# A change to a kernel

A Trainium2 kernel in raw Bass. Each change is traced through the code before it is run; then its result is given, and at the end why.

## The inputs

From the reference program:

~~~python
D_MODEL = 1024
BATCH = 1
SEQ = 512
DEPTH = 1
HEAD_DIM = 64
A_Q_HEADS = 6
A_KV_HEADS = 2
A_GROUPS = A_Q_HEADS // A_KV_HEADS
B_Q_HEADS = 6
B_KV_HEADS = 2
B_GROUPS = B_Q_HEADS // B_KV_HEADS
M_HEADS = 4
N_MEM = 256
GRID_W = 64
Q_BLOCK = 128
WINDOW = 128
ROPE_THETA = 10000.0
N_BRANCHES = 3
N_EXPERTS = 32
TOP_K = 4
D_EXPERT = D_MODEL
SWIGLU_ALPHA = 1.702
SWIGLU_LIMIT = 7.0
MOE_BLOCK = 128
EPS = 1e-6
A_Q = A_Q_HEADS * HEAD_DIM
A_KV = A_KV_HEADS * HEAD_DIM
B_Q = B_Q_HEADS * HEAD_DIM
B_KV = B_KV_HEADS * HEAD_DIM
M_Q = M_HEADS * HEAD_DIM
GATE_W = N_BRANCHES * D_MODEL
IN_WIDTH = A_Q + 2 * A_KV + B_Q + 2 * B_KV + M_Q + GATE_W
kernel_name = "hybrid_gated_gqa_window_memory_moe_encoder"
_drawn_inputs = setup_inputs
def setup_inputs(seed: int = 0) -> dict:
    key = jax.random.key(seed)
    ks = jax.random.split(key, 24)
    f32 = jnp.float32
    w = lambda k, shape, fan_in: jax.random.normal(k, shape, f32) * fan_in ** -0.5
    gain = lambda k, shape: 1.0 + 0.02 * jax.random.normal(k, shape, f32)
    small = lambda k, shape, sc: sc * jax.random.normal(k, shape, f32)
    L = DEPTH
    return {
        "x": jax.random.normal(ks[0], (BATCH, SEQ, D_MODEL), f32),
        "mem": jax.random.normal(ks[1], (BATCH, N_MEM, D_MODEL), f32),
        "norm_mix": gain(ks[2], (L, D_MODEL)),
        "w_in": w(ks[3], (L, D_MODEL, IN_WIDTH), D_MODEL),
        "q_norm_a": gain(ks[4], (L, HEAD_DIM)),
        "k_norm_a": gain(ks[5], (L, HEAD_DIM)),
        "sink_b": small(ks[6], (L, B_Q_HEADS), 0.5),
        "norm_mem": gain(ks[7], (L, D_MODEL)),
        "w_mem_kv": w(ks[8], (L, D_MODEL, 2 * M_Q), D_MODEL),
        "w_branch_a": w(ks[9], (L, A_Q, D_MODEL), A_Q),
        "w_branch_b": w(ks[10], (L, B_Q, D_MODEL), B_Q),
        "w_branch_m": w(ks[11], (L, M_Q, D_MODEL), M_Q),
        "w_out": w(ks[12], (L, D_MODEL, D_MODEL), D_MODEL),
        "norm_ffn": gain(ks[13], (L, D_MODEL)),
        "w_router": w(ks[14], (L, D_MODEL, N_EXPERTS), D_MODEL),
        "b_router": small(ks[15], (L, N_EXPERTS), 0.01),
        "w_gate_up": w(ks[16], (L, N_EXPERTS, D_MODEL, 2 * D_EXPERT), D_MODEL),
        "b_gate_up": small(ks[17], (L, N_EXPERTS, 2 * D_EXPERT), 0.02),
        "w_down": w(ks[18], (L, N_EXPERTS, D_EXPERT, D_MODEL), D_EXPERT),
        "b_down": small(ks[19], (L, N_EXPERTS, D_MODEL), 0.02),
        "norm_final": gain(ks[20], (D_MODEL,)),
    }
def setup_inputs(seed=0):
    import zlib
    import numpy as np
    out = dict(_drawn_inputs(seed))
    spreads = {}
    factors = {'norm_mix': 3.018,
     'q_norm_a': 6.422,
     'k_norm_a': 7.023,
     'sink_b': 61.576,
     'norm_mem': 5.471,
     'b_gate_up': 18.361,
     'b_down': 21.312,
     'norm_final': 8.678,
     'norm_ffn': 4.428,
     'b_router': 6.634}
    for name, (base, spread) in spreads.items():
        noise = np.random.default_rng([zlib.crc32(name.encode()), seed]).standard_normal(out[name].shape)
        drawn = base * np.exp(spread * noise) if base else spread * noise
        out[name] = __import__('jax').numpy.asarray(drawn.astype(out[name].dtype))
    for name, factor in factors.items():
        out[name] = (out[name] * factor).astype(out[name].dtype)
    return out
~~~

## The kernel

This version passes the check below. Parts that the changes do not touch are left out, as marked.

~~~python
from contextlib import ExitStack
import numpy as np
import concourse.bass as bass
from concourse import mybir
ALU = mybir.AluOpType
ACT = mybir.ActivationFunctionType
AX_X = mybir.AxisListType.X
F32 = mybir.dt.float32
F32R = mybir.dt.float32r
BF16 = mybir.dt.bfloat16
I32 = mybir.dt.int32
U32 = mybir.dt.uint32
P = 128
D = 1024
SEQ = 512
TB = SEQ // P
KD = D // P
N_MEM = 256
MB = N_MEM // P
HD = 64
N_Q = 6
GROUPS = 3
M_HEADS = 4
GRID_W = 64
EPS = 1e-6
SCALE = HD ** -0.5
MASKED = -1e30
N_EXP = 32
TOP_K = 4
ALPHA = 1.702
LIMIT = 7.0
SLOTS = 96
MAX_JOBS = (SEQ * TOP_K + N_EXP * (SLOTS - 1)) // SLOTS + 1
MOST_BLOCKS = -(-SEQ // SLOTS)
MIN_PAIRS = SEQ * TOP_K // SLOTS // 2
NJ = MAX_JOBS + MAX_JOBS % 2 + 1
CHOICES = TB * TOP_K
LIMIT_SIG = LIMIT * ALPHA
QA, KA, VA = 0, 384, 512
QB, KB, VB = 640, 1024, 1152
QM, GATES = 1280, 1536
COLS = 512
UNIT = KD * COLS
W_ROPE = 4 * TB * HD
def constants():
    pos = np.arange(SEQ, dtype=np.int32)
    def cos_sin(p, d):
        inv = np.float32(10000.0) ** (-np.arange(0, d, 2, dtype=np.float32) / np.float32(d))
        ang = p.astype(np.float32)[:, None] * inv[None, :].astype(np.float32)
        c, s = np.cos(ang), np.sin(ang)
        return np.concatenate([c, c], 1), np.concatenate([-s, s], 1)
# ... lines 52 to 63 left out
    before = (p[:, None] < p[None, :]).astype(np.float32)
# ... lines 65 to 70 left out
    def __init__(self, eng, sem, start=0):
        self.eng, self.sem, self.n = eng, sem, start
    def inc(self, ins):
        ins.then_inc(self.sem, 1)
        self.n += 1
    def link(self, ins):
        self.inc(ins)
        self.eng.wait_ge(self.sem, self.n)
def encoder_kernel(nc, x, mem, norm_mix, w_in, q_norm_a, k_norm_a, sink_b, norm_mem, w_mem_kv,
# ... lines 80 to 82 left out
    with ctx:
        KIB = 1024
        base = -(-nc.sbuf_base // 32) * 32
        ctx.enter_context(nc.sbuf_tensor("whole_sbuf", [P, (nc.sbuf_usable_end - base - 64) // 4], F32))
        def sb(name, shape, dt, at):
            return nc.alloc_sbuf_tensor_at(name, shape, dt, offset=base + at)
        def sem(name):
            return ctx.enter_context(nc.semaphore(name))
# ... lines 91 to 126 left out
        def small(name, shape, dt):
            nonlocal at
            t = sb(name, shape, dt, at)
            size = int(np.prod(shape[1:])) * (2 if dt == BF16 else 4)
            at += -(-size // 32) * 32
            return t
# ... lines 133 to 162 left out
        before = small("before", [P, P], F32)
# ... lines 164 to 194 left out
        A_AT = (96, 104, 64, 72, 80, 88, 32, 40, 48, 56, 144, 152)
# ... lines 196 to 203 left out
        sg_sb = sb("sg_sb", [SLOTS, D], F32, 180 * KIB)
        act_sb = sb("act_sb", [SLOTS, D], F32, 184 * KIB)
        y_sb = sb("y_sb", [SLOTS, D], F32, 188 * KIB)
# ... lines 207 to 229 left out
        ps = ctx.enter_context(nc.psum_tensor("ps", [P, 8, 512], F32))
        h2_rows = nc.dram_tensor("h2_rows", (SEQ + SLOTS, D), F32).ap()
        x_rows = nc.dram_tensor("x_rows", (SEQ + SLOTS, D), F32).ap()
# ... lines 233 to 261 left out
        gemm_ps = sem("gemm_ps")
# ... lines 263 to 323 left out
        under_limit = sem("under_limit")
        sg_ready = sem("sg_ready")
        l_ready = sem("l_ready")
        gs_ready = sem("gs_ready")
        act_ready = sem("act_ready")
# ... lines 329 to 346 left out
        def kview(t, k, n):
            return t[:, 0:k * n].rearrange("p (k n) -> p k n", k=k)
# ... lines 349 to 365 left out
        UNITS = 18
        BANK = [0 if u == 3 else 4 * (u % 2) for u in range(18)]
        UNIT_K = [KD] * 4 + [KD, 3, KD, 3, KD, 2] * 2 + [KD, KD]
        UNIT_TB = [TB, TB, TB, MB] + [TB] * 14
        GEMMS = [0]
# ... lines 371 to 376 left out
        def halves(u):
            mid = (UNIT_K[u] + 1) // 2
            return ((0, mid), (mid, UNIT_K[u]))
        def split_high(act, u, parts=(0, 1)):
            if u >= 2:
                act.wait_ge(gemm_ps, GEMMS[u - 1])
            for n in parts:
                a, b = halves(u)[n]
                act.wait_ge(*((first_in, 16) if u == a == 0 else (raw_in[u % 2], RAW_BASE[u])))
                nc.scalar.activation(wh[u % 2][:, a * COLS:b * COLS], raw[u % 2][:, a * COLS:b * COLS],
                                     ACT.Copy).then_inc(wh_done, 1)
        def split_low(dve, u, parts=(0, 1)):
            for n in parts:
                a, b = halves(u)[n]
                dve.wait_ge(wh_done, 2 * u + n + 1)
                nc.vector.tensor_tensor(wl[u % 2][:, a * COLS:b * COLS], raw[u % 2][:, a * COLS:b * COLS],
                                        wh[u % 2][:, a * COLS:b * COLS].bitcast(F32), ALU.subtract).then_inc(wl_done, 1)
        HEADS = [("a", GROUPS * g + j, g, j) for g in range(2) for j in range(GROUPS)]
        HEADS += [("m", m // 2 + GROUPS * (m % 2), m % 2, 6 + m // 2) for m in range(M_HEADS)]
        HEADS += [("b", GROUPS * g + j, g, GROUPS + j) for g in range(2) for j in range(GROUPS)]
        NH = len(HEADS)
        FIRST = {n: "amb".index(HEADS[n][0]) for n in range(NH) if n == 0 or HEADS[n][0] != HEADS[n - 1][0]}
        FIRST_B = M_HEADS + N_Q
        WIDTH = {"m": N_MEM, "a": SEQ, "b": 3 * P}
        PAIRS = (GROUPS, M_HEADS // 2, GROUPS)
        PREP_BANKS = [0, 4, 7, 11]
        PREP_LOW = [0, 4, 7, 11]
        PREP_HIGH = [0, 3, 5, 8]
        def window(qb):
            lo, hi = max(qb - 1, 0), min(qb + 2, TB)
            return lo, hi, lo - (qb - 1)
        wgu = w_gate_up[0].rearrange("e (k p) n -> e p k n", p=P)
        wdn = w_down[0].rearrange("e (k p) n -> e p k n", p=P)
        DN_PARTS = KD // 2
        PARTS, A_SLOTS, H_SLOTS = KD + DN_PARTS, 12, 8
        H_LEAD, LOW_LEAD = 8, 7
        W1, G1 = 2 * UNITS, GEMMS[UNITS]
        def value(i, per_pair, plus):
            return i * (2 * per_pair) + plus
        def stream(b, p):
            return KD + b * PARTS + p
        def wait_raw(eng, i, m):
            eng.wait_ge(part_in[m % A_SLOTS], i * 32 + 16 * (m // A_SLOTS + 1))
        def wait_high(eng, i, m):
            eng.wait_ge(wh_done, i * (2 * PARTS) + (W1 + m + 1))
        def wait_low(eng, i, m):
            eng.wait_ge(wl_done, i * (2 * PARTS) + (W1 + m + 1))
        def wait_part(eng, i, m):
            eng.wait_ge(gemm_ps, i * (2 * PARTS) + (G1 + m + 1))
# ... lines 426 to 431 left out
            def load_unit(u):
                if u >= 2:
                    sp.wait_ge(wl_done, 2 * (u - 1))
                for dst, src in unit_parts(u):
                    sp.dma_start(dst, src).then_inc(raw_in[u % 2], 16)
# ... lines 437 to 463 left out
            def load_gu(e, m, k):
                sp.dma_start(a_w[m % A_SLOTS][:], wgu[e, :, k, :]).then_inc(part_in[m % A_SLOTS], 16)
            def load_dn(e, m, q):
                sp.dma_start(a_w[m % A_SLOTS][:].rearrange("p (k n) -> p k n", k=2), wdn[e, :, 2 * q:2 * q + 2, :]).then_inc(part_in[m % A_SLOTS], 16)
# ... lines 468 to 514 left out
        def _(act):
# ... lines 516 to 536 left out
            def take_mem():
                for q in range(KD // 2):
                    act.wait_ge(tr_ps, KD + q + 1)
                    for k in (2 * q, 2 * q + 1):
                        ins = nc.scalar.activation(mem_hi[:, k, :], ps[:, 4 + q, (k % 2) * N_MEM:(k % 2 + 1) * N_MEM], ACT.Identity,
                                                   scale=gains[:, KD + k:KD + k + 1])
                    ins.then_inc(h_hi_done, 1)
            def take_proj(u, pieces, row=0):
                for t in range(UNIT_TB[u]):
                    if u == 0 and t == 2:
                        take_mem()
                    act.wait_ge(gemm_ps, GEMMS[u] + t + 1)
                    for dst, a, b in pieces(t):
                        src, n = ps[:, BANK[u] + t, a:b], b - a
                        if n == N_Q * HD:
                            dst = dst.rearrange("p (j g d) -> p g j d", g=2, d=HD)
                            src = src.rearrange("p (g j d) -> p g j d", g=2, d=HD)
                        ins = nc.scalar.activation(dst, src, ACT.Copy, scale=row_rstd[:, row + t:row + t + 1])
                    ins.then_inc(proj_done, 1)
# ... lines 556 to 563 left out
            def prepare(b):
                for j in range(PAIRS[b]):
                    act.wait_ge(qk_ps, PREP_BANKS[b] + j + 1)
                    nc.scalar.activation(q_t[0:HD, j, :], ps[0:HD, 4 + j, :], ACT.Copy).then_inc(qk_low, 1)
                act.wait_ge(qk_ps, PREP_BANKS[b + 1])
                nc.scalar.activation(k_t[:], ps[:, 4 + PAIRS[b], :], ACT.Copy).then_inc(qk_low, 1)
# ... lines 570 to 583 left out
            def take_probs_t(n):
                kind = HEADS[n][0]
                if n:
                    act.wait_ge(y_ps, n)
                for qb in range(TB):
                    act.wait_ge(pt_ps, TB * n + qb + 1)
                    lo, hi = window(qb)[:2] if kind == "b" else (0, WIDTH[kind] // P)
                    nc.scalar.activation(probs_t[:, lo:hi, qb * P:(qb + 1) * P],
                                         ps[:, 4 + qb % 2, 0:(hi - lo) * P].rearrange("p (c q) -> p c q", q=P),
                                         ACT.Copy).then_inc(pt_done, 1)
            def take_y(n):
                half, chunk = HEADS[n][2:]
                act.wait_ge(y_ps, n + 1)
                nc.scalar.activation(y_t[HD * half:HD * (half + 1), chunk, :], ps[HD * half:HD * (half + 1), 6 + n % 2, :],
                                     ACT.Copy).then_inc(y_done, 1)
            act.wait_ge(q_zero, 1)
            prepare(0)
            act.wait_ge(gemm_ps, GEMMS[4])
            take_proj(3, lambda t: [(kv_mem[:, t, :], 0, COLS)], row=TB)
            exps(0)
            for n in range(NH):
# ... lines 605 to 619 left out
            def take_merged(ks):
                for k in ks:
                    act.wait_ge(mt_ps, k + 1)
                    nc.scalar.activation(h_hi[:, k, :], ps[:, k, :], ACT.Copy).then_inc(m_hi_done, 1)
# ... lines 624 to 635 left out
            def square(t):
                act.wait_ge(x2_done, TB + t + 1)
                if t:
                    act.wait_ge(sq2_done, t)
                nc.scalar.activation(ps[:, 2:4, :], x2[:, t, :].rearrange("p (a n) -> p a n", a=2), ACT.Square,
                                     accum_out=row_ss[:, t:t + 1]).then_inc(sq2_done, 1)
            def root(t):
                act.wait_ge(ms2_ready, t + 1)
                nc.scalar.activation(row_rt[:, t:t + 1], row_ms[:, t:t + 1], ACT.Sqrt).then_inc(rt2_ready, 1)
            def take_x2(t):
                act.wait_ge(x2t_ps, t + 1)
                if t:
                    act.wait_ge(lg_ps, t)
                nc.scalar.activation(x2_t[:, 4:8, :], ps[:, 1, :].rearrange("p (k m) -> p k m", k=4),
                                     ACT.Copy).then_inc(x2t_a, 1)
            def moe_high(i, m):
                wait_raw(act, i, m)
                if m >= H_SLOTS or not isinstance(i, int):
                    wait_part(act, i, m - H_SLOTS)
                nc.scalar.activation(h_w[m % H_SLOTS][:], a_w[m % A_SLOTS][:], ACT.Copy).then_inc(wh_done, 1)
            act.wait_ge(gemm_ps, GEMMS[17])
            for m in range(2):
                moe_high(0, m)
            for t in range(TB):
                square(t)
                take_x2(t)
                root(t)
            act.wait_ge(gemm_ps, G1)
            moe_high(0, 2)
            for t in range(TB):
                act.wait_ge(top_ready, t + 1)
                nc.scalar.activation(top_e[:, t, :], top_v[:, t, 0:TOP_K], ACT.Exp, bias=top_neg[:, t:t + 1],
                                     accum_out=top_sum[:, t:t + 1]).then_inc(top_exp, 1)
            def of_two_banks(n):
                return ps[:, n:n + 2, 0:4 * SLOTS]
            def name_gu(j):
                nc.scalar.activation(expert_gu[:], job_hot_b[:, bass.ds(j, 1)].to_broadcast([96, SLOTS]), ACT.Copy).then_inc(expert_gu_ready, 1)
            def name_dn(j):
                nc.scalar.activation(expert_dn[:], job_hot_b[:, bass.ds(j, 1)].to_broadcast([96, SLOTS]), ACT.Copy).then_inc(expert_dn_ready, 1)
            def take_xt(j):
                act.wait_ge(x_ps, j + 1)
                nc.scalar.activation(xt_hi[:].rearrange("p (h k) m -> p h (k m)", h=2), of_two_banks(6), ACT.Copy).then_inc(xt_hi_done, 1)
            def take_act(j):
                act.wait_ge(at_ps, j + 1)
                nc.scalar.activation(at_hi[:].rearrange("p (h k) m -> p h (k m)", h=2), of_two_banks(6), ACT.Copy).then_inc(at_hi_done, 1)
            def sigmoid(j):
                nc.scalar.activation(sg_sb[:].rearrange("p (h n) -> p h n", h=2), ps[0:SLOTS, 0:2, :], ACT.Relu, bias=limits[0:SLOTS, 0:1],
                                     scale=-1.0).then_inc(under_limit, 1)
                act.wait_ge(under_limit, j + 1)
                nc.scalar.activation(sg_sb[:], sg_sb[:], ACT.Sigmoid, bias=limits[0:SLOTS, 1:2], scale=-ALPHA).then_inc(sg_ready, 1)
            def keep_gate(j, b):
                nc.scalar.activation(y_gate[:, b:b + 1], slot_gates[:, bass.ds(j, 1)], ACT.Copy).then_inc(gate_kept, 1)
            def take_y(j, b):
                act.wait_ge(gate_kept, j + 1)
                act.wait_ge(added, j * 16 + 16)
                nc.scalar.activation(y_sb[:].rearrange("p (h n) -> p h n", h=2), ps[0:SLOTS, 4:6, :], ACT.Copy,
                                     scale=y_gate[:, b:b + 1]).then_inc(y_ready, 1)
            for m in (3, 4, 5):
                moe_high(0, m)
            act.wait_ge(limits_ready, 1)
            nc.scalar.activation(mark_act[:], ones[0:1, 0:1], ACT.Copy).then_inc(y_ready, 1)
            take_xt(0)
            act.wait_ge(table_ready, 1)
            act.wait_ge(vals_ready, 1)
            for m in (6, 7):
                moe_high(0, m)
            for p in range(KD):
                if p == 1:
                    act.wait_ge(hot_b_ready, 1)
                    name_gu(1)
                if p == KD - 1:
                    wait_part(act, 0, KD - 1)
                    sigmoid(0)
                moe_high(0, p + H_LEAD)
            take_xt(1)
            act.wait_ge(slots_ready, 1)
            pairs_but_one = act.value_load(job_table[0:1, 1, 1:2], min_val=MIN_PAIRS - 1, max_val=NJ // 2 - 1)
            with act.Fori(0, pairs_but_one) as i:
                for b in range(2):
                    j = i * 2 + b
                    for p in range(PARTS):
                        if p == 2:
                            take_act(j)
                        if p == KD - 1:
                            wait_part(act, i, stream(b, p))
                            sigmoid(j + 1)
                        if p == KD + 1:
                            take_xt(j + 2)
                        moe_high(i, stream(b, p) + H_LEAD)
                        if p == 0:
                            name_dn(j)
                            keep_gate(j, b)
                        if p == 1:
                            name_gu(j + 2)
                    take_y(j, b)
            for p in range(KD):
                if p == 2:
                    take_act(pairs_but_one * 2)
                if p == KD - 1:
                    wait_part(act, pairs_but_one, stream(0, p))
                    sigmoid(pairs_but_one * 2 + 1)
                moe_high(pairs_but_one, stream(0, p) + H_LEAD)
                if p == 0:
                    name_dn(pairs_but_one * 2)
                    keep_gate(pairs_but_one * 2, 0)
# ... lines 741 to 754 left out
        def _(pool):
# ... lines 756 to 767 left out
                def to_parts(rows):
                    step.link(nc.gpsimd.tensor_copy(part[rows, :], bias_f[rows, :]))
                def take_off(rows):
                    step.link(nc.gpsimd.tensor_tensor(bias_f[rows, :], bias_f[rows, :], part[rows, :], ALU.subtract))
# ... lines 772 to 778 left out
            def mark(n):
                pool.wait_ge(marked, n)
                nc.gpsimd.tensor_tensor(mark_sb[:], ones[0:1, 0:1], ones[0:1, 0:1], ALU.mult).then_inc(marked, 1)
            def keep_row(row, j):
                nc.gpsimd.tensor_tensor(row, slot_rows[:, bass.ds(j, 1)], no_rows[:], ALU.add).then_inc(rows_kept, 1)
            def gather(s, rows):
                nc.gpsimd.indirect_dma_start(out=xg[s][:], out_offset=None, in_=h2_rows,
                                             in_offset=bass.IndirectOffsetOnAxis(ap=rows, axis=0)).then_inc(xg_in[s], 16)
            def add_rows(s):
                nc.gpsimd.indirect_dma_start(out=x_rows, out_offset=bass.IndirectOffsetOnAxis(ap=sum_row[:, s:s + 1], axis=0),
                                             in_=y_sb[:], in_offset=None, compute_op=ALU.add).then_inc(added, 16)
            pool.dma_start(x_rows[SEQ:SEQ + SLOTS, :], x[0, 0:SLOTS, :]).then_inc(added, 16)
            pool.wait_ge(rows_out, 16 * (1 + 2 * TB))
            nc.gpsimd.memset(limits[:, 0:1], LIMIT)
            nc.gpsimd.memset(limits[:, 1:2], LIMIT_SIG).then_inc(limits_ready, 1)
            nc.gpsimd.memset(no_rows[:], 0).then_inc(marked, 1)
# ... lines 795 to 803 left out
            def spread(v, n):
                return v.rearrange("p (c a) -> p c a", a=1).to_broadcast([P, CHOICES, n])
# ... lines 806 to 816 left out
            def scatter(j, b):
                pool.wait_ge(y_ready, j + 2)
                pool.wait_ge(added, j * 16 + 16)
                mark(j * 3 + 4)
                add_rows(b)
# ... lines 822 to 842 left out
        def _(dve):
# ... lines 844 to 854 left out
            dve.wait_ge(sq_done, TB + MB)
            nc.vector.tensor_scalar(row_ms[:, 0:6], row_ss[:, 0:6], 1.0 / D, EPS, ALU.mult, ALU.add).then_inc(ms_ready, 1)
            dve.wait_ge(rt_ready, 1)
            nc.vector.reciprocal(row_rstd[:, 0:6], row_rt[:, 0:6]).then_inc(rstd_ready, 1)
# ... lines 859 to 869 left out
            step.link(nc.vector.tensor_reduce(head_ss[:], squares[:].rearrange("p t (h d) -> p (t h) d", d=HD), AX_X, ALU.add))
            nc.vector.tensor_scalar(head_ss[:], head_ss[:], 1.0 / HD, EPS, ALU.mult, ALU.add).then_inc(ms_ready, 1)
            dve.wait_ge(rt_ready, 2)
            step.link(nc.vector.reciprocal(head_ss[:], head_rt[:]))
# ... lines 874 to 903 left out
            def prepare(b):
                for j in range(PAIRS[b]):
                    dve.wait_ge(qk_ps, PREP_BANKS[b] + j + 1)
                    nc.vector.tensor_copy(q_t[HD:P, GROUPS + j, :], ps[HD:P, 4 + j, :]).then_inc(qk_high, 1)
            def maxima(n, half):
                kind, h = HEADS[n][:2]
                qs = slice(2 * half, 2 * half + 2)
                dve.wait_ge(score_ps, TB * n + 2 * half + 2)
                m = head_max[:, n % 2, qs]
                step.link(nc.vector.tensor_reduce(m, ps[:, qs, 0:WIDTH[kind]], AX_X, ALU.max))
                if kind == "b":
                    step.link(nc.vector.tensor_tensor(m, m, sinks8[:, h, qs], ALU.max))
                nc.vector.tensor_scalar(neg_max[:, n % 2, qs], m, -SCALE, None, ALU.mult).then_inc(max_ready, 1)
            def normalise(n, half):
                kind = HEADS[n][0]
                qs = slice(2 * half, 2 * half + 2)
                total = row_sum[:, n % 2, qs]
                dve.wait_ge(exp_done, TB * n + 2 * half + 2)
                if kind == "b":
                    dve.wait_ge(sink_done, 2 * (n - FIRST_B) + half + 1)
                    step.link(nc.vector.tensor_tensor(total, total, sink_exp[:, n % 2, qs], ALU.add))
                step.link(nc.vector.reciprocal(row_inv[:, n % 2, qs], total))
                for qb in range(2 * half, 2 * half + 2):
                    p = probs[:, qb, 0:WIDTH[kind]]
                    nc.vector.tensor_scalar(p, p, row_inv[:, n % 2, qb:qb + 1], None, ALU.mult).then_inc(probs_ready, 1)
            dve.wait_ge(q_zero, 1)
            for n in range(NH):
# ... lines 931 to 948 left out
            def take_merged(ks):
                for k in ks:
                    dve.wait_ge(m_hi_done, k + 1)
                    nc.vector.tensor_tensor(h_lo[:, k, :], ps[:, k, :], h_hi[:, k, :].bitcast(F32), ALU.subtract).then_inc(m_lo_done, 1)
            for i in range(6):
# ... lines 954 to 959 left out
                for t in range(TB):
# ... lines 961 to 970 left out
                    dve.wait_ge(gated_done, TB * i + t + 1)
                    nc.vector.tensor_tensor(m, m, gated[:, t % 2, :], ALU.add).then_inc(merge_done, 1)
                if i == 5:
                    split_low(dve, 16, (1,))
                    take_merged(range(KD // 2, KD))
                split_low(dve, 7 + 2 * i)
            def moe_low(i, m):
                wait_high(dve, i, m)
                nc.vector.tensor_tensor(l_w[m % A_SLOTS][:], a_w[m % A_SLOTS][:], h_w[m % H_SLOTS][:].bitcast(F32),
                                        ALU.subtract).then_inc(wl_done, 1)
            def add_x(n, t):
                dve.wait_ge(gemm_ps, GEMMS[16 + n] + t + 1)
                v = x2[:, t, n * COLS:(n + 1) * COLS]
                nc.vector.tensor_tensor(v, v, ps[:, 4 * n + t, :], ALU.add).then_inc(x2_done, 1)
            def norm_h2(t):
                dve.wait_ge(sq2_done, t + 1)
                nc.vector.tensor_scalar(row_ms[:, t:t + 1], row_ss[:, t:t + 1], 1.0 / D, EPS, ALU.mult, ALU.add).then_inc(ms2_ready, 1)
                dve.wait_ge(rt2_ready, t + 1)
                step.link(nc.vector.reciprocal(row_rstd[:, t:t + 1], row_rt[:, t:t + 1]))
                nc.vector.scalar_tensor_tensor(out=h2[:, t, :], in0=x2[:, t, :], scalar=row_rstd[:, t:t + 1], in1=ffn_gain[:],
                                               op0=ALU.mult, op1=ALU.mult).then_inc(h2_done, 1)
            def take_x2(t):
                dve.wait_ge(x2t_ps, t + 1)
                if t:
                    dve.wait_ge(lg_ps, t)
                nc.vector.tensor_copy(x2_t[:, 0:4, :], ps[:, 0, :].rearrange("p (k m) -> p k m", k=4)).then_inc(x2t_d, 1)
            def take_top(t):
                dve.wait_ge(lg_ps, t + 1)
                step.link(nc.vector.scalar_tensor_tensor(out=logits[:, t, :], in0=ps[:, 4 + t, 0:N_EXP], scalar=row_rstd[:, t:t + 1], in1=router_b[:],
                                                         op0=ALU.mult, op1=ALU.add))
                step.link(nc.vector.max(top_v[:, t, :], logits[:, t, :]))
                step.inc(nc.vector.max_index(top_i[:, t, :], top_v[:, t, :], logits[:, t, :]))
                nc.vector.tensor_scalar(top_neg[:, t:t + 1], top_v[:, t, 0:1], -1.0, None, ALU.mult).then_inc(top_ready, 1)
            experts = counter[:, 0:N_EXP].rearrange("p (e k) -> p e k", k=1).to_broadcast([P, N_EXP, TOP_K])
            def choose(t):
                dve.wait_ge(dve_chain, step.n)
                step.link(nc.vector.tensor_copy(top_if[:, t, :], top_i[:, t, :]))
                step.link(nc.vector.tensor_tensor(one_hot[:, t, :, :], experts,
                                                  top_if[:, t:t + 1, 0:TOP_K].to_broadcast([P, N_EXP, TOP_K]), ALU.is_equal))
                step.link(nc.vector.tensor_reduce(chosen[:, t, :], one_hot[:, t, :, :], AX_X, ALU.add))
                ins = nc.vector.tensor_tensor(chosen_sum[:, t + 1, :], chosen_sum[:, t, :], chosen[:, t, :], ALU.add)
                if t == TB - 1:
                    ins.then_inc(chosen_ready, 1)
                else:
                    step.inc(ins)
# ... lines 1016 to 1020 left out
            step.inc(nc.vector.tensor_scalar(dest_vals[:, :, 0].rearrange("p (t k) -> p t k", t=TB),
                                             cols[:, 0:TB].rearrange("p (t a) -> p t a", a=1).to_broadcast([P, TB, TOP_K]), 1.0, None, ALU.add))
            dve.wait_ge(x2_in, 16 * TB)
            for t in range(TB):
                add_x(0, t)
            moe_low(0, 0)
            for t in range(TB):
                add_x(1, t)
                if t == 0:
                    moe_low(0, 1)
                take_x2(t)
                norm_h2(t)
# ... lines 1033 to 1035 left out
            step.link(nc.vector.scalar_tensor_tensor(out=rank_0[:].rearrange("p (t a) -> p t a", a=1),
                                                     in0=ps[:, 0, 0:P].rearrange("p (t e) -> p t e", t=TB)[:, :, 0:1], scalar=1.0,
                                                     in1=chosen[:, :, 0:1], op0=ALU.add, op1=ALU.mult))
            nc.vector.tensor_tensor(slot_hot_0[:], counter[:, 1:SLOTS + 1].rearrange("p (a s) -> p a s", a=1).to_broadcast([P, TB, SLOTS]),
                                    rank_0[:].rearrange("p (t a) -> p t a", a=1).to_broadcast([P, TB, SLOTS]), ALU.is_equal).then_inc(hot_0_ready, 1)
            for m in range(MOST_BLOCKS):
                step.inc(nc.vector.tensor_scalar(count_gt[:, m, :], ps[:, 0, P:P + N_EXP], float(SLOTS * m), None, ALU.is_gt))
            dve.wait_ge(row_0_ps, 1)
            step.link(nc.vector.tensor_scalar(row_miss_0[:], ps[0:SLOTS, 2, 0:1], 0.0, cols[0:SLOTS, 4:5], ALU.is_equal, ALU.mult))
            nc.vector.scalar_tensor_tensor(out=gather_row[:, 0:1], in0=row_miss_0[:], scalar=-1.0, in1=ps[0:SLOTS, 2, 0:1],
                                           op0=ALU.add, op1=ALU.add).then_inc(row_0_ready, 1)
            step.link(nc.vector.tensor_reduce(blocks[:], count_gt[:].rearrange("p m e -> p e m"), AX_X, ALU.add))
            step.link(nc.vector.tensor_scalar(blocks[:, 0:1], blocks[:, 0:1], 1.0, None, ALU.max))
            for g in range(3):
                step.inc(nc.vector.tensor_tensor_scan(blocks_end[:, g, :], ones[:, 0:N_EXP], blocks[:], 0.0, ALU.mult, ALU.add))
            dve.wait_ge(dve_chain, step.n)
            for g in range(3):
                nc.vector.tensor_tensor(blocks_start[:, g, :], blocks_end[:, g, :], blocks[:], ALU.subtract).then_inc(blocks_ready, 1)
            step.inc(nc.vector.tensor_scalar(job_table[0:1, 1, 1:2], blocks_end[0:1, 0, N_EXP - 1:N_EXP], 0.5, -0.75, ALU.mult, ALU.add))
            dve.wait_ge(blocks_ready, 3)
            step.link(nc.vector.scalar_tensor_tensor(out=place[:], in0=blocks_start[:, 0:1, :].to_broadcast([P, TB, N_EXP]), scalar=float(SLOTS),
                                                     in1=ps[:, 0, 0:P].rearrange("p (t e) -> p t e", t=TB), op0=ALU.mult, op1=ALU.add))
            dve.wait_ge(blocks_ps, 1)
            step.inc(nc.vector.tensor_tensor(job_ge[:], counter[0:96, 0:NJ], ps[0:96, 1, P:P + NJ], ALU.is_ge))
# ... lines 1060 to 1067 left out
            for t in range(TB):
                step.inc(nc.vector.tensor_reduce(dest[:, t * TOP_K:(t + 1) * TOP_K], place_hot[:, t, :, :].rearrange("p e k -> p k e"), AX_X, ALU.add))
            dve.wait_ge(hot_ready, 1)
            nc.vector.tensor_copy(job_hot_b[:], job_hot[:]).then_inc(hot_b_ready, 1)
            dve.wait_ge(dve_chain, step.n)
            step.link(nc.vector.tensor_scalar(dest_job[:], dest[:], 1.0 / SLOTS, 0.5 / SLOTS - 0.5, ALU.mult, ALU.add))
            step.link(nc.vector.tensor_copy(dest_jobf[:], dest_job[:]))
            step.inc(nc.vector.scalar_tensor_tensor(out=dest_slot[:], in0=dest_jobf[:], scalar=-float(SLOTS), in1=dest[:],
                                                    op0=ALU.mult, op1=ALU.add))
            dve.wait_ge(top_exp, TB)
            step.link(nc.vector.reciprocal(top_inv[:], top_sum[:]))
            step.inc(nc.vector.tensor_tensor(dest_vals[:, :, 1].rearrange("p (t k) -> p t k", t=TB), top_e[:],
                                             top_inv[:].rearrange("p (t a) -> p t a", a=1).to_broadcast([P, TB, TOP_K]), ALU.mult))
            def number_hots():
                dve.wait_ge(dve_chain, step.n)
                dve.wait_ge(rows_out, 16 * (1 + 2 * TB))
                nc.vector.tensor_tensor(job_hots[:], counter[:, 0:NJ].rearrange("p (a j) -> p a j", a=1).to_broadcast([P, CHOICES, NJ]),
                                        dest_jobf[:].rearrange("p (c a) -> p c a", a=1).to_broadcast([P, CHOICES, NJ]), ALU.is_equal).then_inc(hots_ready, 1)
                nc.vector.tensor_tensor(slot_hot[:], counter[:, 0:SLOTS].rearrange("p (a j) -> p a j", a=1).to_broadcast([P, CHOICES, SLOTS]),
                                        dest_slot[:].rearrange("p (c a) -> p c a", a=1).to_broadcast([P, CHOICES, SLOTS]), ALU.is_equal).then_inc(hots_ready, 1)
            def take_slots():
                dve.wait_ge(slots_ps, 1)
                step.inc(nc.vector.tensor_copy(slot_gates[:], ps[0:SLOTS, 5, NJ:2 * NJ]))
                step.link(nc.vector.tensor_scalar(row_miss[:], ps[0:SLOTS, 5, 0:NJ], 0.0, cols[0:SLOTS, 4:5], ALU.is_equal, ALU.mult))
                nc.vector.scalar_tensor_tensor(out=slot_rows[:], in0=row_miss[:], scalar=-1.0, in1=ps[0:SLOTS, 5, 0:NJ],
                                               op0=ALU.add, op1=ALU.add).then_inc(slots_ready, 1)
            def low_xt(j):
                dve.wait_ge(xt_hi_done, j + 1)
                nc.vector.tensor_tensor(xt_lo[:].rearrange("p (h k) m -> p h (k m)", h=2), ps[:, 6:8, 0:4 * SLOTS],
                                        xt_hi[:].bitcast(F32).rearrange("p (h k) m -> p h (k m)", h=2), ALU.subtract).then_inc(xt_lo_done, 1)
            def low_act(j):
                dve.wait_ge(at_hi_done, j + 1)
                nc.vector.tensor_tensor(at_lo[:].rearrange("p (h k) m -> p h (k m)", h=2), ps[:, 6:8, 0:4 * SLOTS],
                                        at_hi[:].bitcast(F32).rearrange("p (h k) m -> p h (k m)", h=2), ALU.subtract).then_inc(at_lo_done, 1)
            def clamp(j):
                nc.vector.tensor_scalar(act_sb[:].rearrange("p (h n) -> p h n", h=2), ps[0:SLOTS, 2:4, :], LIMIT, -LIMIT,
                                        ALU.min, ALU.max).then_inc(l_ready, 1)
            def activate(j):
                dve.wait_ge(sg_ready, j + 1)
                sg = sg_sb[:].rearrange("p (h n) -> p h n", h=2)
                nc.vector.scalar_tensor_tensor(out=sg, in0=ps[0:SLOTS, 0:2, :], scalar=LIMIT, in1=sg,
                                               op0=ALU.min, op1=ALU.mult).then_inc(gs_ready, 1)
                dve.wait_ge(l_ready, j + 1)
                dve.wait_ge(gs_ready, j + 1)
                nc.vector.scalar_tensor_tensor(out=act_sb[:], in0=act_sb[:], scalar=1.0, in1=sg_sb[:],
                                               op0=ALU.add, op1=ALU.mult).then_inc(act_ready, 1)
            low_xt(0)
            moe_low(0, 2)
            number_hots()
            for m in range(3, LOW_LEAD):
                moe_low(0, m)
            take_slots()
            dve.wait_ge(row_1_used, 1)
            for p in range(KD):
                if p == KD - 1:
                    wait_part(dve, 0, p)
                    clamp(0)
                moe_low(0, p + LOW_LEAD)
                if p == KD - 1:
                    activate(0)
            low_xt(1)
            pairs_but_one = dve.value_load(job_table[0:1, 1, 1:2], min_val=MIN_PAIRS - 1, max_val=NJ // 2 - 1)
            with dve.Fori(0, pairs_but_one) as i:
                for b in range(2):
                    j = i * 2 + b
                    for p in range(PARTS):
                        if p == 2:
                            low_act(j)
                        if p == KD - 1:
                            wait_part(dve, i, stream(b, p))
                            clamp(j + 1)
                        if p == KD + 1:
                            low_xt(j + 2)
                        moe_low(i, stream(b, p) + LOW_LEAD)
                        if p == KD - 1:
                            activate(j + 1)
            for p in range(KD + 1):
                if p == 2:
                    low_act(pairs_but_one * 2)
                if p == KD - 1:
                    wait_part(dve, pairs_but_one, stream(0, p))
                    clamp(pairs_but_one * 2 + 1)
                if p == KD:
                    activate(pairs_but_one * 2 + 1)
                moe_low(pairs_but_one, stream(0, p) + LOW_LEAD)
            low_act(pairs_but_one * 2 + 1)
            dve.wait_ge(fgain_in, 16)
            for t in range(TB):
                dve.wait_ge(fsq_done, t + 1)
                nc.vector.tensor_scalar(f_ms[:, t:t + 1], f_ss[:, t:t + 1], 1.0 / D, EPS, ALU.mult, ALU.add).then_inc(fms_ready, 1)
                dve.wait_ge(frt_ready, t + 1)
                step.link(nc.vector.reciprocal(f_rstd[:, t:t + 1], f_rt[:, t:t + 1]))
# ... lines 1160 to 1162 left out
        def _(pe):
            def three(bank, hi, lo, w_hi, w_lo, start, stop):
                nc.tensor.matmul(bank, hi, w_hi, start=start, stop=False)
                nc.tensor.matmul(bank, hi, w_lo, start=False, stop=False)
                return nc.tensor.matmul(bank, lo, w_hi, start=False, stop=stop)
            def gemm(u, hi, lo, free, ks=None, ready=None, between=None):
                n_k = UNIT_K[u]
                ks = ks or range(n_k)
                mid = halves(u)[0][1]
                h_w, l_w = kview(wh[u % 2], n_k, COLS), kview(wl[u % 2], n_k, COLS)
                for t in range(UNIT_TB[u]):
                    free(t)
                    for k in ks:
                        if t == 0 and ready:
                            ready(k)
                        if t == 0 and k in (0, mid):
                            pe.wait_ge(wl_done, 2 * u + (2 if k else 1))
                        if between:
                            between(t, k)
                        m = slice(t * P, (t + 1) * P)
                        last = three(ps[:, BANK[u] + t, :], hi[:, k, m], lo[:, k, m], h_w[:, k, :], l_w[:, k, :], k == 0, k == n_k - 1)
                    if ks[-1] == n_k - 1:
                        last.then_inc(gemm_ps, 1)
            def turn(bank, col, src):
                n = src.shape[0]
                return nc.tensor.transpose(ps[0:src.shape[1], bank, col:col + n], src, ident[0:n, 0:n])
# ... lines 1189 to 1192 left out
            def warm_up(bank, n):
                for _ in range(n):
                    nc.tensor.matmul(ps[:, bank, 3 * P:4 * P], ones[:], ones[:], start=True, stop=True)
# ... lines 1196 to 1204 left out
            warm_up(0, 19)
            gemm(0, h_hi, h_lo, lambda t: pe.wait_ge(h_lo_done, t + 1), ready=lambda k: pe.wait_ge(h_lo_done, k + 1))
            pe.wait_ge(mem_in, 16 * MB)
            for k in range(KD):
                for t in range(MB):
                    last = turn(4 + k // 2, (k % 2) * N_MEM + t * P, mem_sb[:, t, k * P:(k + 1) * P])
                if k % 2:
                    last.then_inc(tr_ps, 1)
            gemm(1, h_hi, h_lo, lambda t: pe.wait_ge(h_lo_done, KD + t + 1))
            gemm(2, h_hi, h_lo, lambda t: pe.wait_ge(proj_done, t + 1))
            def prepare(n):
                b = FIRST[n]
# ... lines 1217 to 1219 left out
                else:
                    pe.wait_ge(pt_done, TB * n)
                    pe.wait_ge(y_done, n)
                    pe.wait_ge(rope_done, 2)
                q0, k0 = ((QA, KA), (QM, None), (QB, KB))[b]
                for j in range(PAIRS[b]):
                    for t in range(TB):
# ... lines 1227 to 1257 left out
            def turn_probs(n, qb):
                kind = HEADS[n][0]
                pe.wait_ge(probs_ready, TB * n + qb + 1)
                if qb >= 2 or n:
                    pe.wait_ge(pt_done, TB * n + qb - 1)
                lo, hi, off = window(qb) if kind == "b" else (0, WIDTH[kind] // P, 0)
                for c in range(hi - lo):
                    last = turn(4 + qb % 2, c * P, probs[:, qb, (off + c) * P:(off + c + 1) * P])
                last.then_inc(pt_ps, 1)
# ... lines 1267 to 1282 left out
            prepare(0)
            gemm(3, mem_hi, mem_lo, lambda t: pe.wait_ge(proj_done, 2 * TB + t + 1))
            for qb in range(TB):
                scores(0, qb)
# ... lines 1287 to 1296 left out
            def turn_merged(ks, free):
                if ks[0]:
                    pe.wait_ge(merge_done, 4 * TB)
                for k in ks:
                    free(k)
                    for t in range(TB):
                        last = turn(k, t * P, merged[:, t, k * P:(k + 1) * P])
                    last.then_inc(mt_ps, 1)
            for i in range(6):
                def gate_bank(t):
                    if i == 0:
                        pe.wait_ge(exp_done, TB * NH)
                    else:
                        pe.wait_ge(gate_done, TB * (i - 1) + t + 1)
                def branch_bank(t):
                    if i == 0:
                        pe.wait_ge(y_lo_done, 1)
                    else:
                        pe.wait_ge(gated_done, TB * (i - 1) + t + 1)
                gemm(4 + 2 * i, h_hi, h_lo, gate_bank)
                if i == 5:
                    pe.wait_ge(merge_done, 2 * TB)
                    turn_merged(range(KD // 2), lambda k: pe.wait_ge(gate_done, 5 * TB + k + 1))
                k0 = (0, 3, 6)[i % 3]
                gemm(5 + 2 * i, y_hi[:, k0:, :], y_lo[:, k0:, :], branch_bank)
            mid = KD // 2
            gemm(16, h_hi, h_lo, lambda t: pe.wait_ge(m_lo_done, mid), range(mid))
            turn_merged(range(mid, KD), lambda k: None)
            gemm(16, h_hi, h_lo, lambda t: None, range(mid, KD), lambda k: pe.wait_ge(m_lo_done, k + 1))
            def turn_x2(t):
                pe.wait_ge(x2_done, TB + t + 1)
                if t:
                    pe.wait_ge(x2t_a, t)
                    pe.wait_ge(x2t_d, t)
                for k in range(KD):
                    last = turn(k // 4, (k % 4) * P, x2[:, t, k * P:(k + 1) * P])
                last.then_inc(x2t_ps, 1)
            def route(t):
                pe.wait_ge(router_g_ready, 1)
                pe.wait_ge(x2t_a, t + 1)
                pe.wait_ge(x2t_d, t + 1)
                for k in range(KD):
                    last = nc.tensor.matmul(ps[:, 4 + t, 0:N_EXP], x2_t[:, k, :], router_g[:, k, :], start=k == 0, stop=k == KD - 1)
                last.then_inc(lg_ps, 1)
            def router_between(t, k):
                if t and k == 2:
                    turn_x2(t - 1)
                if t and k == 5:
                    route(t - 1)
            def stay_awake(n):
                for _ in range(n):
                    nc.tensor.matmul(ps[:, 5, 0:P], ones[:], ones[:], start=True, stop=True)
            gemm(17, h_hi, h_lo, lambda t: None, between=router_between)
            turn_x2(TB - 1)
            route(TB - 1)
# ... lines 1352 to 1371 left out
            def slot_tables(k):
                if k == 4:
                    pe.wait_ge(vals_ready, 1)
                    for c in range(CHOICES):
                        last = nc.tensor.matmul(ps[0:SLOTS, 5, 0:2 * NJ], slot_hot[:, c, :], job_vals[:, c, :, :].rearrange("p v j -> p (v j)"),
                                                start=c == 0, stop=c == CHOICES - 1)
                    last.then_inc(slots_ps, 1)
            def turn_tokens(s):
                for k in range(KD):
                    last = turn(6 + k // 4, (k % 4) * SLOTS, xg[s][:, k * P:(k + 1) * P])
                last.then_inc(x_ps, 1)
            def turn_act(j):
                pe.wait_ge(act_ready, j + 1)
                for k in range(KD):
                    last = turn(6 + k // 4, (k % 4) * SLOTS, act_sb[:, k * P:(k + 1) * P])
                last.then_inc(at_ps, 1)
            def gate_up(i, j, m0, between):
                pe.wait_ge(expert_gu_ready, j + 1)
                for n in range(4):
                    nc.tensor.matmul(ps[0:SLOTS, n, :], expert_gu[:], bias_gu[:, n * COLS:(n + 1) * COLS], start=True, stop=False)
                pe.wait_ge(xt_lo_done, j + 1)
                for k in range(KD):
                    m = m0 + k
                    w_h, w_l = h_w[m % H_SLOTS], l_w[m % A_SLOTS]
                    wait_high(pe, i, m)
                    for x_part in (xt_hi, xt_lo):
                        for n in range(4):
                            nc.tensor.matmul(ps[0:SLOTS, n, :], x_part[:, k, :], w_h[:, n * COLS:(n + 1) * COLS], start=False, stop=False)
                    wait_low(pe, i, m)
                    for n in range(4):
                        last = nc.tensor.matmul(ps[0:SLOTS, n, :], xt_hi[:, k, :], w_l[:, n * COLS:(n + 1) * COLS], start=False, stop=k == KD - 1)
                    last.then_inc(gemm_ps, 1)
                    between(k)
            def down(i, j, m0, between):
                pe.wait_ge(expert_dn_ready, j + 1)
                pe.wait_ge(y_ready, j + 1)
                for n in range(2):
                    nc.tensor.matmul(ps[0:SLOTS, 4 + n, :], expert_dn[:], bias_down[:, n * COLS:(n + 1) * COLS], start=True, stop=False)
                pe.wait_ge(at_lo_done, j + 1)
                for q in range(DN_PARTS):
                    m = m0 + q
                    w_h, w_l = h_w[m % H_SLOTS], l_w[m % A_SLOTS]
                    wait_high(pe, i, m)
                    for k in range(2):
                        for a_part in (at_hi, at_lo):
                            for n in range(2):
                                nc.tensor.matmul(ps[0:SLOTS, 4 + n, :], a_part[:, 2 * q + k, :], w_h[:, (2 * k + n) * COLS:(2 * k + n + 1) * COLS],
                                                 start=False, stop=False)
                    wait_low(pe, i, m)
                    for k in range(2):
                        for n in range(2):
                            last = nc.tensor.matmul(ps[0:SLOTS, 4 + n, :], at_hi[:, 2 * q + k, :], w_l[:, (2 * k + n) * COLS:(2 * k + n + 1) * COLS],
                                                    start=False, stop=q == DN_PARTS - 1 and k == 1)
                    last.then_inc(gemm_ps, 1)
                    between(q)
            pe.wait_ge(xg_in[0], 16)
            turn_tokens(0)
            pe.wait_ge(table_ready, 1)
            gate_up(0, 0, 0, slot_tables)
            pe.wait_ge(xg_in[1], 16)
            turn_tokens(1)
            pairs_but_one = pe.value_load(job_table[0:1, 1, 1:2], min_val=MIN_PAIRS - 1, max_val=NJ // 2 - 1)
            with pe.Fori(0, pairs_but_one) as i:
                for b in range(2):
                    j = i * 2 + b
                    def last_act(k):
                        if k == 1:
                            turn_act(j)
                    def next_tokens(q):
                        if q == 0:
                            pe.wait_ge(xg_in[b], i * 16 + 32)
                            turn_tokens(b)
                    pe.wait_ge(gs_ready, j + 1)
                    pe.wait_ge(l_ready, j + 1)
                    gate_up(i, j + 1, stream(b, 0), last_act)
                    down(i, j, stream(b, KD), next_tokens)
            j = pairs_but_one * 2
            def last_act_but_one(k):
                if k == 1:
                    turn_act(j)
            def last_act_of_all(q):
                if q == 2:
                    turn_act(j + 1)
            pe.wait_ge(gs_ready, j + 1)
            pe.wait_ge(l_ready, j + 1)
            gate_up(pairs_but_one, j + 1, stream(0, 0), last_act_but_one)
            down(pairs_but_one, j, stream(0, KD), last_act_of_all)
            down(pairs_but_one, j + 1, stream(0, PARTS), lambda q: None)
_INS = ["x", "mem", "norm_mix", "w_in", "q_norm_a", "k_norm_a", "sink_b", "norm_mem", "w_mem_kv", "w_branch_a", "w_branch_b",
        "w_branch_m", "w_out", "norm_ffn", "w_router", "b_router", "w_gate_up", "b_gate_up", "w_down", "b_down", "norm_final"]
def kernel(**inputs):
    import concourse.bacc as bacc
# ... lines 1464 to 1467 left out
    for name, a in [(n, inputs[n]) for n in _INS] + [("fixed", fixed), ("rope", rope)]:
        a = np.ascontiguousarray(a)
        arrays[f"in_{name}"] = a
        args.append(nc.dram_tensor(f"in_{name}", a.shape, mybir.dt.from_np(a.dtype), kind="ExternalInput").ap())
    out = nc.dram_tensor("out_x", (1, SEQ, D), F32, kind="ExternalOutput").ap()
# ... lines 1473 to 1476 left out
~~~

## The check

Each version is built for the chip and then run in the instruction-level simulator with its race detector on. The run must end, and the outputs must be finite and agree with the reference within bounds. A version can fail by a data race, a semaphore race, a deadlock, NaN or inf, wrong values, a read of memory that it has not written, or a refusal by the build. The simulator fills memory that was never written with NaN and refuses most reads of bytes that still belong to an earlier tile.

## Change 1, to the kernel above

~~~diff
--- before.py
+++ after.py
@@ -678,9 +678,11 @@
             def take_act(j):
                 act.wait_ge(at_ps, j + 1)
                 nc.scalar.activation(at_hi[:].rearrange("p (h k) m -> p h (k m)", h=2), of_two_banks(6), ACT.Copy).then_inc(at_hi_done, 1)
-            def sigmoid(j):
+            def sigmoid(j, between=None):
                 nc.scalar.activation(sg_sb[:].rearrange("p (h n) -> p h n", h=2), ps[0:SLOTS, 0:2, :], ACT.Relu, bias=limits[0:SLOTS, 0:1],
                                      scale=-1.0).then_inc(under_limit, 1)
+                if between:
+                    between()
                 act.wait_ge(under_limit, j + 1)
                 nc.scalar.activation(sg_sb[:], sg_sb[:], ACT.Sigmoid, bias=limits[0:SLOTS, 1:2], scale=-ALPHA).then_inc(sg_ready, 1)
             def keep_gate(j, b):
@@ -705,9 +707,8 @@
                     name_gu(1)
                 if p == KD - 1:
                     wait_part(act, 0, KD - 1)
-                    sigmoid(0)
+                    sigmoid(0, lambda: take_xt(1))
                 moe_high(0, p + H_LEAD)
-            take_xt(1)
             act.wait_ge(slots_ready, 1)
             pairs_but_one = act.value_load(job_table[0:1, 1, 1:2], min_val=MIN_PAIRS - 1, max_val=NJ // 2 - 1)
             with act.Fori(0, pairs_but_one) as i:
@@ -1118,14 +1119,21 @@
                 moe_low(0, m)
             take_slots()
             dve.wait_ge(row_1_used, 1)
-            for p in range(KD):
-                if p == KD - 1:
-                    wait_part(dve, 0, p)
-                    clamp(0)
-                moe_low(0, p + LOW_LEAD)
-                if p == KD - 1:
-                    activate(0)
+            for m in range(LOW_LEAD, LOW_LEAD + 3):
+                moe_low(0, m)
+            wait_part(dve, 0, KD - 1)
+            clamp(0)
+            nc.vector.tensor_scalar(y_sb[:].rearrange("p (h n) -> p h n", h=2), ps[0:SLOTS, 0:2, :], LIMIT, None, ALU.min).then_inc(gs_ready, 1)
             low_xt(1)
+            moe_low(0, LOW_LEAD + 3)
+            dve.wait_ge(sg_ready, 1)
+            dve.wait_ge(gs_ready, 1)
+            step.link(nc.vector.tensor_tensor(sg_sb[:], sg_sb[:], y_sb[:], ALU.mult))
+            dve.wait_ge(l_ready, 1)
+            nc.vector.scalar_tensor_tensor(out=act_sb[:], in0=act_sb[:], scalar=1.0, in1=sg_sb[:],
+                                           op0=ALU.add, op1=ALU.mult).then_inc(act_ready, 1)
+            for m in range(LOW_LEAD + 4, LOW_LEAD + KD):
+                moe_low(0, m)
             pairs_but_one = dve.value_load(job_table[0:1, 1, 1:2], min_val=MIN_PAIRS - 1, max_val=NJ // 2 - 1)
             with dve.Fori(0, pairs_but_one) as i:
                 for b in range(2):
@@ -1430,6 +1438,7 @@
             gate_up(0, 0, 0, slot_tables)
             pe.wait_ge(xg_in[1], 16)
             turn_tokens(1)
+            pe.wait_ge(under_limit, 1)
             pairs_but_one = pe.value_load(job_table[0:1, 1, 1:2], min_val=MIN_PAIRS - 1, max_val=NJ // 2 - 1)
             with pe.Fori(0, pairs_but_one) as i:
                 for b in range(2):
~~~

### Trace

1. The hunks in order.
 - `sigmoid(j, between=None)`: an optional call between the Relu (reads PSUM banks 0-1, writes `sg_sb`) and the wait on `under_limit`.
 - ACT prologue: `sigmoid(0, lambda: take_xt(1))`. `take_xt(1)` (reads banks 6-7, writes `xt_hi`) moves ahead of the Sigmoid and of `moe_high(0, 15)`.
 - DVE prologue: lows 7-9, clamp, a new `tensor_scalar` min from banks 0-1 into `y_sb` that raises `gs_ready`, `low_xt(1)`, low 10, multiply `sg_sb` by `y_sb`, final product into `act_sb`, lows 11-14.
 - PE: `pe.wait_ge(under_limit, 1)` before the loop.

2. Are all low parts still produced, in order? The old loop gave m = 0+7 .. 7+7, that is 7..14. The new code gives 7, 8, 9, then `LOW_LEAD + 3` = 10, then 11..14. That is eight increments of `wl_done` in the same order, and the loop still begins at stream(0,0)+7 = 15. Closed.

3. Can `wait_part(dve, 0, KD - 1)` hang with only lows 7-9 issued? It needs gemm part 7, which needs highs and lows 0..7. Low 7 precedes the wait. ACT has issued highs through 14 before its own wait on part 7. High 14 waits for part 6 and raw 14; slot 14 % 12 = 2 was read by low 2, also issued earlier. The loads' own waits are left out, but slot reuse asks no more than part 2, which PE finishes before part 6. Closed on the printed lines.

4. Does `take_xt(1)` inside `sigmoid` form a cycle? It waits for `x_ps >= 2`. PE raises that after `gate_up(0, 0, 0, ...)`, `xg_in[1] >= 16` and `turn_tokens(1)`. PE's `under_limit` wait comes after `turn_tokens(1)`, and ACT issued the Relu before `take_xt(1)`, so neither waits on the other. The gather for slot 1 is in partly unprinted Pool code; `slots_ready` comes from `take_slots()`, which DVE still runs before low 7. DVE then waits at `low_xt(1)` for `xt_hi_done >= 2`, which ACT gives without needing low 10. `sg_ready` 1 follows on ACT. No cycle.

5. Slot reuse with lows 10-14 delayed: low 10 reads `h_w[2]`. Its next writer is high 18, which waits for part 10, and PE part 10 waits for low 10. Low 12 writes `l_w[0]`: `wait_high` for 12 means ACT passed part 4, hence PE finished part 0. Low 14 reads `h_w[6]`, overwritten by high 22 only after part 14. Closed by `wait_part(act, i, m - H_SLOTS)`.

6. xt buffers: `x_ps` 2 follows all of gate_up 0 in PE order. The Trainium skill's TensorE page states that matmuls complete in program order, so rewriting `xt_hi` and `xt_lo` is after their readers. `turn_act(0)` rewrites banks 6-7 after `pe.wait_ge(xt_lo_done, j + 1)` with 2, so both readers are done.

7. The new operands: min has one PSUM tensor input, partitions 0-95, fp32, 2 x 512 elements viewed against 1024 of `y_sb`. The multiply has two SBUF inputs starting at partition 0. Legal. Values: min(g, 7) times the sigmoid, then times (clamped up + 1), the same formula as `activate`.

8. Who else uses `y_sb`? Its first former writer is the loop's ACT `take_y(0, 0)`. The DVE read of `y_sb` precedes `act_ready` 1; PE `turn_act(0)` waits for that and raises `at_ps`; ACT `take_act(0)` waits for `at_ps`, then reaches `take_y(0, 0)` later. `add_rows` reads `y_sb` only after `pool.wait_ge(y_ready, j + 2)`. The scratch use is ordered with printed users. Whether an earlier buffer shares offset 188 KiB lies in omitted allocation lines.

9. Same-engine hazards on DVE: min to multiply is covered by `dve.wait_ge(gs_ready, 1)`, clamp to product by `l_ready`, multiply to product by `step.link`. Sigmoid to multiply is covered by `sg_ready`. Counts: `gs_ready`, `l_ready`, `act_ready` and `sg_ready` each reach 1 in the prologue, as before. At loop i=0, b=0, `activate(j + 1)` wants 2 and gets it. A middle trip i=5, b=1 wants j+2 = 12 after twelve increments. The final trip keeps the same one-per-job rule.

10. Overwriting banks 0-3 at the first loop gate_up: PE waits `gs_ready >= 1` (min has read 0-1), `l_ready >= 1` (clamp has read 2-3) and the new `under_limit >= 1` (Relu has read 0-1). Formerly `gs_ready` implied `sg_ready`; the new wait restores that. `sg_sb` is rewritten by the Relu for job 1 after part stream(0,7), behind `turn_act(0)` at k == 1, which waits for `act_ready` 1. Closed.

11. What orders the two readers of banks 0-1? ACT: `wait_part(act, 0, KD - 1)`, then Relu from `ps[0:SLOTS, 0:2, :]`. DVE: `wait_part(dve, 0, KD - 1)`, `clamp(0)`, then min from `ps[0:SLOTS, 0:2, :]`. Both hang on the same gemm count, G1+8. DVE waits for no ACT semaphore between that wait and the min; `low_xt(1)` with `xt_hi_done` comes after the min. The old `activate` had `dve.wait_ge(sg_ready, j + 1)` before its read of these banks, putting it after the Relu. That order is now gone.

12. Do two reads matter? Data-wise neither changes the banks. The Trainium skill's PSUM page states that two engines on one bank and quadrant at once raise `PSUM_COLLISION`, ScalarE-read with VectorE-read included, and that colliding readers mostly get wrong data. Both accesses cover quadrants 0-2 of banks 0 and 1.

13. Can they coincide? The clamp streams 1024 elements from PSUM at 0.96 GHz, about 1.07 us plus fixed cost. The Relu streams 1024 at 1.2 GHz, about 0.85 us plus fixed cost. If both leave the wait together, the Relu may end just before the min begins. But ACT must first finish highs through 14, with raw 14 loaded, while DVE needs only lows through 9. ACT can therefore arrive about a microsecond late, and the Relu falls on the min. Nothing prevents it.

14. Do neighbouring printed reads show this pattern already? `prepare` splits a bank by partitions, ACT on 0:HD and DVE on HD:P, which are different quadrants. `take_x2` gives ACT bank 1 and DVE bank 0. `low_xt` follows `xt_hi_done`. `clamp` uses banks 2-3 against the Relu's 0-1. The min against the Relu is the one printed pair without quadrant, bank or semaphore separation.

15. Weighing: parts, counts, buffer reuse, values and progress all close. The standing fault is the unordered ACT Relu and DVE min on banks 0-1, a bank conflict by missing order. It is met at job 0, before the loop. The doubt is whether the detector counts read against read. The forecast is a race report on PSUM; if such pairs are not reported, the version passes, since `pe.wait_ge(under_limit, 1)` protects the overwrite.

Verdict before the run: it fails with a data race (chance of passing: 36 in 100).

### Result

The version failed with a data race.

~~~text
PsumBankConflict: PSUM bank conflict (core 0): Activation READ(ps) and the earlier DVE READ(ps) both use PSUM bank 0, partitions 0-31, and nothing orders them: the earlier instruction is DVE instruction #457 and engine Activation is only synchronized with DVE instructions through #453.
Prior Instruction I-3003 : DVE TensorScalarPtr out=[dt.float32@y_sb_190_set:[[1024, 96], [1, 1024]]] in=[dt.float32@ps_set:[[4096, 96], [1, 1024]], 7] op0=AluOpType.min reverse0=False op1=AluOpType.bypass reverse1=False apply_transpose=False is_tensor_scalar_addr=False is_scalar_tensor_tensor=False is_tensor_tensor_scan=False negate_second_output=False  update:S[gs_ready]++1
Current Instruction I-1478 : ACT Activation wait:S[gemm_ps]>=78 out=[dt.float32@sg_sb_188_set:[[1024, 96], [1, 1024]]] in=[dt.float32@ps_set:[[4096, 96], [1, 1024]], dt.float32@limits_197_set:[[2, 96], [1, 1]], -1, 0] func=ActivationFunctionType.Relu  update:S[under_limit]++1
~~~

## Trying a fix

Step 11 found it. The prior I-3003 is DVE #457, the min into `y_sb`; the current I-1478 is ACT's Relu, behind `gemm_ps` 78 and DVE only through #453. The min must wait for the Relu's own `under_limit` increment; `clamp(0)` may stay ahead.

~~~diff
--- before.py
+++ after.py
@@ -1124,4 +1124,5 @@
             wait_part(dve, 0, KD - 1)
             clamp(0)
+            dve.wait_ge(under_limit, 1)
             nc.vector.tensor_scalar(y_sb[:].rearrange("p (h n) -> p h n", h=2), ps[0:SLOTS, 0:2, :], LIMIT, None, ALU.min).then_inc(gs_ready, 1)
             low_xt(1)
~~~

The Relu attaches `under_limit` 1 and finishes before the min reads banks 0-1. It needs only part 7 and highs through 14, so lows 0-9, already issued, suffice and no cycle forms. No count changes, and `take_xt(1)` still overlaps the min on other banks. The later `under_limit` increment follows ACT's own wait for 1. The remaining doubt is a hidden conflict after the Relu, in the moved `take_xt(1)` or the delayed lows; steps 4 to 10 close those. Chance of passing: 91 in 100.

The patched version passed the check.

The pass confirms that the added `dve.wait_ge(under_limit, 1)` removes the conflict and that progress, values and reuse of `y_sb` hold in the simulator; the patched version was not run on a chip. It cures the fault. It gives up only the min's freedom to run before or beside the Relu; the min may still run beside `take_xt(1)` and the Sigmoid. `pe.wait_ge(under_limit, 1)` is now implied by `gs_ready`. No printed place needs the same repair.

## Why change 1 failed

The rule is the Trainium skill's PSUM page: two engines' accesses to one bank and quadrant must be ordered, reads against reads included. Before the change, `activate` read banks 0-1 behind `dve.wait_ge(sg_ready, j + 1)`, and the Sigmoid that raises `sg_ready` followed ACT's own wait on `under_limit`. A chip would be harmed whenever the two reads overlap.

The trace in hindsight. Step 11 decided it, by tracing both reads to the same gemm count and noting the lost `sg_ready` wait; step 12 supplied the rule.

Step 9 is false in its middle trip: "i=5, b=1 wants j+2 = 12 after twelve increments". There j = 5 * 2 + 1 = 11, so `activate(j + 1)` waits for 13, and the thirteenth increment meets it. The one-per-job rule still holds.

Step 10 is false where it says that the new wait "restores that": `pe.wait_ge(under_limit, 1)` shows that the Relu is done, not that `sg_ready` was raised. The Relu is what the overwrite of banks 0-1 needs, so its closure stands.

Step 13's "about a microsecond late" is an estimate that no run shows. Steps 4 and 8 leaned on left-out Pool and allocation lines, and step 3 on left-out load waits.

The first result settles the doubt of step 15: the checker reports read against read. The pass of the patched version supports the closures on progress and values in the simulator.

To carry over. When a PSUM read or write is added, or moved out from behind a semaphore wait, check every other engine's access to the same bank and quadrant, reads included. Two engines released by the same matmul count are not ordered with each other by that count.
